# A change to a kernel

A Trainium2 kernel in raw Bass. Each change is traced through the code before it is run; then its result is given, and at the end why.

## The inputs

From the reference program:

~~~python
D_MODEL = 1024
BATCH = 1
SEQ = 256
DEPTH = 1
MLSTM_HEADS = 4
MLSTM_WIDTH = D_MODEL
MLSTM_HEAD_DIM = MLSTM_WIDTH // MLSTM_HEADS
MLSTM_CHUNK = 64
CONV_WIDTH = 4
ATTN_PATTERNS = ((128, 1), (512, 4), (2048, 16))
ATTN_GROUP_HEADS = 4
ATTN_HEAD_DIM = 128
ATTN_HEADS = ATTN_GROUP_HEADS * len(ATTN_PATTERNS)
ATTN_WIDTH = ATTN_HEADS * ATTN_HEAD_DIM
ATTN_OUT_WIDTH = ATTN_GROUP_HEADS * ATTN_HEAD_DIM
ATTN_BLOCK = 128
ALIBI_MAX_BIAS = 8.0
N_EXPERTS = 16
N_EXPERT_GROUPS = 4
EXPERTS_PER_GROUP = N_EXPERTS // N_EXPERT_GROUPS
TOP_K = 2
D_FF_EXPERT = 512
IN_SPLITS = (MLSTM_WIDTH, MLSTM_WIDTH, MLSTM_WIDTH, MLSTM_WIDTH, 2 * MLSTM_HEADS,
             ATTN_WIDTH, ATTN_WIDTH, ATTN_WIDTH, D_MODEL, D_MODEL)
IN_COLS = sum(IN_SPLITS)
EPS = 1e-6
kernel_name = "hybrid_mlstm_dilated_alibi_moe_block"
_drawn_inputs = setup_inputs
def setup_inputs(seed: int = 0) -> dict:
    key = jax.random.key(seed)
    ks = jax.random.split(key, 24)
    nrm = lambda k, shape, s: jax.random.normal(k, shape, jnp.float32) * s
    D, H = D_MODEL, MLSTM_HEADS
    i_b = nrm(ks[5], (DEPTH, H), 0.1)
    f_b = jnp.linspace(3.0, 6.0, H, dtype=jnp.float32)[None, :] + nrm(ks[6], (DEPTH, H), 0.1)
    return {
        "x": nrm(ks[0], (BATCH, SEQ, D), 1.0),
        "c": nrm(ks[1], (BATCH, D), 1.0),
        "ada_w": nrm(ks[2], (DEPTH, D, 6 * D), 0.5 * D ** -0.5),
        "ada_b": nrm(ks[3], (DEPTH, 6 * D), 0.02),
        "w_in": nrm(ks[4], (DEPTH, D, IN_COLS), D ** -0.5),
        "mlstm_conv": nrm(ks[7], (DEPTH, CONV_WIDTH, 2 * MLSTM_WIDTH), CONV_WIDTH ** -0.5),
        "mlstm_gate_b": jnp.concatenate([i_b, f_b], axis=-1),
        "mlstm_norm_g": 1.0 + nrm(ks[8], (DEPTH, MLSTM_WIDTH), 0.02),
        "w_branch_m": nrm(ks[9], (DEPTH, MLSTM_WIDTH, D), MLSTM_WIDTH ** -0.5),
        "w_branch_a": nrm(ks[10], (DEPTH, ATTN_OUT_WIDTH, D), ATTN_OUT_WIDTH ** -0.5),
        "w_out": nrm(ks[11], (DEPTH, D, D), D ** -0.5),
        "router_w": nrm(ks[12], (D, N_EXPERTS), D ** -0.5),
        "router_b": nrm(ks[13], (N_EXPERTS,), 0.01),
        "w_gate_e": nrm(ks[14], (DEPTH, N_EXPERTS, D, D_FF_EXPERT), D ** -0.5),
        "w_up_e": nrm(ks[15], (DEPTH, N_EXPERTS, D, D_FF_EXPERT), D ** -0.5),
        "w_down_e": nrm(ks[16], (DEPTH, N_EXPERTS, D_FF_EXPERT, D), D_FF_EXPERT ** -0.5),
        "norm_mix_g": 1.0 + nrm(ks[17], (DEPTH, D), 0.02),
        "norm_ffn_g": 1.0 + nrm(ks[18], (DEPTH, D), 0.02),
        "final_norm_g": 1.0 + nrm(ks[19], (D,), 0.02),
    }
def setup_inputs(seed=0):
    import zlib
    import numpy as np
    out = dict(_drawn_inputs(seed))
    spreads = {}
    factors = {'mlstm_norm_g': 8.0, 'norm_mix_g': 5.663, 'norm_ffn_g': 2.811, 'final_norm_g': 2.838}
    for name, (base, spread) in spreads.items():
        noise = np.random.default_rng([zlib.crc32(name.encode()), seed]).standard_normal(out[name].shape)
        drawn = base * np.exp(spread * noise) if base else spread * noise
        out[name] = __import__('jax').numpy.asarray(drawn.astype(out[name].dtype))
    for name, factor in factors.items():
        out[name] = (out[name] * factor).astype(out[name].dtype)
    return out
~~~

## The kernel

This version passes the check below. Parts that the changes do not touch are left out, as marked.

~~~python
import math
from contextlib import ExitStack
import concourse.bass as bass
from concourse import mybir
ALU = mybir.AluOpType
ACT = mybir.ActivationFunctionType
F32 = mybir.dt.float32
F32R = mybir.dt.float32r
I32 = mybir.dt.int32
AX_X = mybir.AxisListType.X
P = 128
D = 1024
KT = D // P
T = 256
TT = T // P
NB = 512
KB = 4
EPS = 1e-6
NEG = -1e30
MH, MD = 4, 256
AH, AD, AG = 12, 128, 3
AM = AH // AG
PATTERNS = ((128, 1), (512, 4), (2048, 16))
NE, FF = 16, 512
GROUPS, PER = 4, 4
SLOTS = 64
VISITS = T // SLOTS
# ... lines 28 to 40 left out
GROUP_LIST = IN_GROUPS + [("bm", 0, True), ("bm", NB, True), ("ba", 0, True), ("ba", NB, True),
                          ("wo", 0, False), ("wo", NB, False)]
EARLY = 3
BLOCKS = [(_g, _h * KB, _h == 0, _h == 1) for _h in range(2) for _g in range(EARLY)]
# ... lines 45 to 49 left out
NBLK = len(BLOCKS)
BLK_IN = 2 * len(IN_GROUPS)
AHEAD = RING - 1
CONV_AT = {3: (0, 0), 4: (0, 1), 5: (1, 0), 6: (1, 1), 7: (2, 0), 8: (3, 0), 9: (3, 1), 10: (2, 1)}
# ... lines 54 to 65 left out
ADA_FIRST = 8
# ... lines 67 to 70 left out
STREAM = ([("ada", a) for a in (0, 1, 4, 5)] + [("w", 0), ("w", 1), ("ada", 2), ("ada", 3), ("w", 2)]
          + [("ada", 6), ("ada", 7), ("w", 3)])
for _s in range(2, NBLK):
    if _s + AHEAD < NBLK:
        STREAM.append(("w", _s + AHEAD))
# ... lines 76 to 84 stand in the diff
        ctx.enter_context(nc.sbuf_tensor("arena", [P, (nc.sbuf_usable_end - base) // 4 - 32], F32))
        K = 1024
        def at(name, kib, shape, dt=F32):
            return nc.alloc_sbuf_tensor_at(name, shape, dt, offset=base + int(kib * K))
        small_at = [192 * K]
        def small(name, shape, dt=F32):
            n = 4
            for s in shape[1:]:
                n *= s
            t = nc.alloc_sbuf_tensor_at(name, shape, dt, offset=base + small_at[0])
            small_at[0] += (n + 31) // 32 * 32
            assert base + small_at[0] <= nc.sbuf_usable_end - 256, (name, small_at[0])
            return t
        def sem(name):
            return ctx.enter_context(nc.semaphore(name))
# ... lines 100 to 122 left out
        ha_lo = at("ha_lo", 160, [P, AM, T], F32R)
        h_m = at("h_m", 164, [P, TT, D])
# ... lines 125 to 149 stand in the diff
        neg_tri = small("neg_tri", [P, P])
        turned = small("turned", [P, AG, 384])
        dist = small("dist", [P, T])
        masks = small("masks", [P, AG, T])
        bias_a = small("bias_a", [P, T])
        slot_id = bias_a[:, 0:SLOTS]
# ... lines 156 to 163 left out
        st = small("st", [P, 40])
# ... lines 165 to 171 left out
        am = small("am", [P, 8])
        rw = small("rw", [P, KT, NE])
        rb = small("rb", [P, NE])
# ... lines 175 to 180 stand in the diff
        x_loaded, c_loaded, rows_loaded, small_loaded, bias_loaded = (sem(n) for n in (
            "x_loaded", "c_loaded", "rows_loaded", "small_loaded", "bias_loaded"))
        raw_loaded = [sem(f"raw_loaded{i}") for i in range(RAW)]
        ada_done, ada_turned = sem("ada_done"), sem("ada_turned")
        hi_ready, lo_ready, block_done = sem("hi_ready"), sem("lo_ready"), sem("block_done")
        evac_act, evac_dve = sem("evac_act"), sem("evac_dve")
        consts_ready, acc_zero = sem("consts_ready"), sem("acc_zero")
        pool_step, act_step, dve_step = sem("pool_step"), sem("act_step"), sem("dve_step")
# ... lines 189 to 200 stand in the diff
            pe, act, dve = order["pe"], order["act"], order["dve"]
            pe += ["x_t", "vec_t", "mod_col0"]
            act += ["c_silu", "x_ss", "x_sqrt", "x_up", "u_hi0"]
            dve += ["x_var", "x_norm", "vec", "chan0", "u_f32_0", "u_lo0"]
            for s in range(NBLK):
# ... lines 206 to 252 left out
                if s in BCAST_AT:
                    i = BCAST_AT[s]
                    pe.append(f"bcast{i}"); act.append(f"mod{i}")
                if s in (LAST_BLOCK[23], LAST_BLOCK[24]):
# ... lines 257 to 269 stand in the diff
        where = {n: (e, i + 1) for e, names in order.items() for i, n in enumerate(names)}
        made = {"pe": 0, "act": 0, "dve": 0}
        def after(eng, *events):
            for e in events:
                engine, count = where[e]
                eng.wait_ge(side_sem[engine], count)
        def event(ins, name):
            engine, count = where[name]
            made[engine] += 1
            assert made[engine] == count, (name, made[engine], count)
            ins.then_inc(side_sem[engine], 1)
        def stepper(eng, s):
            count = [0]
            def step(ins):
                count[0] += 1
                ins.then_inc(s, 1)
                eng.wait_ge(s, count[0])
# ... lines 287 to 293 left out
        def evacuated(eng, g):
# ... lines 295 to 298 left out
            eng.wait_ge(evac_dve if e == "dve" else evac_act, groups.index(g) + 1)
# ... lines 300 to 303 left out
        def used_up(eng, item):
            kind, n = item
            if kind == "w":
                eng.wait_ge(lo_ready, n + 1)
            elif n in ADA_PE:
                eng.wait_ge(ada_turned, ADA_PE.index(n) + 1)
            else:
                eng.wait_ge(ada_done, ada_count(n))
# ... lines 312 to 327 left out
        def _(sp):
            sp.dma_start(cs[:], A["c"].rearrange("b (p k) -> (b p) k", k=KT)).then_inc(c_loaded, 16)
            sp.dma_start(x_in[:], A["x"][0].rearrange("(t p) n -> p t n", p=P)).then_inc(x_loaded, 16)
            for n, item in enumerate(STREAM):
                if n >= RAW:
                    used_up(sp, STREAM[n - RAW])
                sp.dma_start(raw[n % RAW][:], block_source(item)).then_inc(raw_loaded[n % RAW], 16)
                if item == ("w", EARLY + 1):
                    sp.wait_ge(acc_zero, 1)
                    sp.dma_start(mod[0:1, :, :], A["ada_b"][0:1, 2 * D:6 * D].rearrange("a (m n) -> a m n", m=4)
                                 ).then_inc(bias_loaded, 16)
                if item == ("w", BLK_IN + 4):
# ... lines 340 to 392 stand in the diff
            step = stepper(pool, pool_step)
# ... lines 394 to 403 left out
            nc.gpsimd.memset(mod[:], 0.0).then_inc(acc_zero, 1)
            after(pool, "a_prob3")
            nc.gpsimd.iota(slot_id, pattern=[[1, SLOTS]], base=0, channel_multiplier=0,
# ... lines 407 to 412 stand in the diff
            step = stepper(act, act_step)
            def split_hi(b):
                src = raw_here(act, ("w", b))
                if b >= RING:
                    act.wait_ge(block_done, b - RING + 1)
                nc.scalar.copy(hi[b % RING][:], src[:]).then_inc(hi_ready, 1)
# ... lines 419 to 421 left out
            act.dma_start(rows[80:96, :], A["ada_b"][0, 0:2 * D].rearrange("(c p) -> c p", p=P)).then_inc(rows_loaded, 16)
# ... lines 423 to 431 left out
            act.dma_start(gate_b[:], A["mlstm_gate_b"][0:1, :].broadcast_to([P, IF_N])).then_inc(small_loaded, 16)
            act.dma_start(rw[:], A["router_w"].rearrange("(k p) n -> p k n", p=P)).then_inc(small_loaded, 16)
            act.dma_start(rb[:], A["router_b"].rearrange("(a n) -> a n", a=1).broadcast_to([P, NE])).then_inc(small_loaded, 16)
# ... lines 435 to 446 left out
            for s in range(NBLK):
# ... lines 448 to 453 left out
                if s in CONV_AT:
                    gq, half = CONV_AT[s]
                    act.wait_ge(block_done, LAST_BLOCK[gq] + 1)
                    for c in range(2 * half, 2 * half + 2):
                        ins = A_(qk_m[:, 4 * gq + c, :], ps[banks_of(gq)[half]][:, (c % 2) * T:(c % 2 + 1) * T], ACT.Copy,
                                 scale=vec[:, 3 * 16 + 4 * gq + c:3 * 16 + 4 * gq + c + 1])
# ... lines 460 to 543 left out
                if s in (LAST_BLOCK[23], LAST_BLOCK[24]):
                    j = s - LAST_BLOCK[23]
                    half = slice(KB * j, KB * (j + 1))
# ... lines 547 to 566 left out
            event(A_(st[:, 24:26], st[:, 24:26], ACT.Sqrt), "x1_sqrt")
# ... lines 568 to 611 stand in the diff
            step = stepper(dve, dve_step)
# ... lines 613 to 618 left out
            def ada(a):
# ... lines 620 to 625 left out
                col = (a // 2) * NB
                dst = acc_a[:, col:col + NB] if a < ADA_FIRST else (
                    mod[:, (col - 2 * D) // D, (col % D):(col % D) + NB])
                for k in range(KB):
                    kk = KB * (a % 2) + k
# ... lines 631 to 639 left out
            def inv_rms(ss, var, name):
                event(V.tensor_scalar(var, ss, 1.0 / D, EPS, ALU.mult, ALU.add), name)
# ... lines 642 to 649 left out
            def modulate(j, bank):
# ... lines 651 to 655 left out
                half = slice(KB * j, KB * (j + 1))
# ... lines 657 to 679 left out
            for s in range(NBLK):
# ... lines 681 to 692 left out
                if s in CONV_AT:
                    gq, half = CONV_AT[s]
                    after(dve, f"conv{s}")
                    for back in (1, 2, 3):
                        for c in range(2 * half, 2 * half + 2):
                            tap = (3 - back) * 16 + 4 * gq + c
                            src = ps[banks_of(gq)[half]][:, (c % 2) * T:(c % 2 + 1) * T]
                            dst = qk_m[:, 4 * gq + c, back:T]
# ... lines 701 to 707 left out
                kind, col, _ = GROUP_LIST[g]
                banks = banks_of(g)
                if end and kind in ("bm", "ba", "wo") and s < NBLK - 1:
                    dve.wait_ge(block_done, s + 1)
# ... lines 712 to 717 left out
                if end and kind == "ba":
# ... lines 719 to 724 left out
                    half = slice(KB * j, KB * (j + 1))
# ... lines 726 to 729 left out
                if end and kind == "wo":
                    j = col // NB
                    if j == 0:
# ... lines 733 to 741 left out
                        V.memset(slot_tab[:, :, VISITS * NE:VISITS * NE + 2], -1.0)
                        V.memset(comb_tab[:, :, VISITS * NE:VISITS * NE + 2], 0.0)
                        for j in range(NE):
# ... lines 745 to 752 stand in the diff
                                after(dve, "wo_t0")
                            else:
                                dve.wait_ge(block_done, s + 1)
# ... lines 756 to 945 left out
            for t in range(TT):
                ins = V.tensor_tensor(slot_tab[:, t, 0:VISITS * NE].rearrange("p (v e) -> p v e", e=NE),
# ... lines 948 to 1008 stand in the diff
            pe.wait_ge(consts_ready, 2)
            def ada_pe(a):
                src = raw_here(pe, ("ada", a))
                for c in range(KB):
                    n = (a // 2) * KB + c
                    for k in range(KB):
                        kk = KB * (a % 2) + k
# ... lines 1016 to 1218 left out
            for t in range(TT):
                after(pe, f"x1_1_t{t}")
                for k in range(KB):
                    ins = tr(ps[6 + t][:, k * P:(k + 1) * P], x_res[:, t, NB + k * P:NB + (k + 1) * P], ident[:])
                event(ins, f"x1_turn1_t{t}")
            for t in range(TT):
# ... lines 1225 to 1234 stand in the diff
            mm(ps[4][:, 0:NE], tri_lt, pick[:, 0, :], start=True, stop=True)
            mm(ps[4][:, NE:2 * NE], ones[:], pick[:, 0, :], start=True, stop=False)
# ... lines 1237 to 1317 stand in the diff
        "w_out", "router_w", "router_b", "w_gate_e", "w_up_e", "w_down_e", "norm_mix_g", "norm_ffn_g", "final_norm_g"]
# ... lines 1319 to 1335 left out
~~~

## The check

Each version is built for the chip and then run in the instruction-level simulator with its race detector on. The run must end, and the outputs must be finite and agree with the reference within bounds. A version can fail by a data race, a semaphore race, a deadlock, NaN or inf, wrong values, a read of memory that it has not written, or a refusal by the build. The simulator fills memory that was never written with NaN and refuses most reads of bytes that still belong to an earlier tile.

## Change 1, to the kernel above

~~~diff
--- before.py
+++ after.py
@@ -76,9 +76,11 @@
     if _s in ADA_AT:
         STREAM.append(("ada", ADA_AT[_s]))
 POS = {item: n for n, item in enumerate(STREAM)}
-CHUNKS = 8
-PAIR_CHUNKS = (("gate", 0), ("up", 0), ("gate", 1), ("up", 1), ("down", 0), ("down", 1))
-BODY = 8
+QUADS = NE // 4
+PAIRS = NE // 2
+RSLOTS = 16
+PARTS = [(matrix, half) for matrix in ("gate", "up", "down") for half in range(2)]
+NPART = len(PARTS)
 def build(nc, A, out):
     with ExitStack() as ctx:
         base = (nc.sbuf_base + 63) // 64 * 64
@@ -125,25 +127,30 @@
         x_res = at("x_res", 164, [P, TT, D])
         mod = at("mod", 172, [P, 4, D])
         ha_f32 = at("ha_f32", 188, [P, AM, T])
-        ring = [at(f"ring{i}", k, [P, KT * FF]) for i, k in enumerate((80, 140, 104, 0, 16, 32, 48, 64))]
+        ring = [at(f"ring{i}", k, [P, KB * FF]) for i, k in enumerate(
+            (80, 88, 140, 148, 104, 112, 0, 8, 16, 24, 40, 64, 48, 72, 32, 56))]
         scratch = at("scratch", 96, [P, TT, D])
+        xg_lo = at("xg_lo", 96, [P, TT, D], F32R)
         x_hat = at("x_hat", 120, [P, TT, D])
+        xe_t = at("xe_t", 120, [P, KT, 4 * SLOTS])
         x_res_t = [at("x_res_t0", 160, [P, KB, T]), at("x_res_t1", 128, [P, KB, T])]
+        xg_hi = at("xg_hi", 128, [P, TT, D], F32R)
+        result = at("result", 128, [P, TT, D])
+        sg = at("sg", 136, [P, FF])
         squares = at("squares", 138, [P, NB])
-        xe_t = at("xe_t", 128, [P, KT, 2 * SLOTS])
-        y_e = at("y_e", 132, [P, D])
-        he = at("he", 136, [P, FF])
-        sg = at("sg", 138, [P, FF])
+        he = at("he", 138, [P, FF])
         rt = at("rt", 156, [P, 16, TT, NE])
-        zeros = at("zeros", 158, [P, NB])
-        onehot = at("onehot", 160, [P, TT, 2 * SLOTS])
-        he_t = at("he_t", 161, [P, 2, FF // P, SLOTS])
-        scat = [at("scat0", 176, [P, T + 2]), at("scat1", 188, [P, T + 2])]
+        onehot = at("onehot", 160, [P, TT, 4 * SLOTS], F32R)
+        he_t = at("he_t", 162, [P, FF // P, 2 * SLOTS])
+        y_hi_e = at("y_hi_e", 164, [P, D], F32R)
+        y_lo_e = at("y_lo_e", 168, [P, D], F32R)
+        y_e = at("y_e", 172, [P, D])
+        scat = [at("scat0", 176, [P, T], F32R), at("scat1", 177, [P, T], F32R)]
         slot_off = at("slot_off", 178, [P, VISITS, NE])
         rw_scaled = at("rw_scaled", 179, [P, KT, NE])
         slot_tab = at("slot_tab", 189.5, [P, TT, VISITS * NE + 2])
         comb_tab = at("comb_tab", 190.25, [P, TT, VISITS * NE + 2])
-        fin_g = at("fin_g", 172, [P, D])
+        fin_g = at("fin_g", 180, [P, D])
         ident = small("ident", [P, P])
         ones = small("ones", [P, P])
         tri_le = small("tri_le", [P, P])
@@ -175,6 +182,7 @@
         ffn_col = small("ffn_col", [P, 2, KT])
         logit_shift = small("logit_shift", [P, NE])
         w_pair = small("w_pair", [P, TT, 2])
+        w_slot = small("w_slot", [P, 2])
         many = small("many", [P, 2])
         many_i = small("many_i", [P, 2], I32)
         ps = [ctx.enter_context(nc.psum_tensor(f"ps{i}", [P, 512], F32)) for i in range(8)]
@@ -189,12 +197,13 @@
         pe_side, act_side, dve_side = sem("pe_side"), sem("act_side"), sem("dve_side")
         qk_ready = sem("qk_ready")
         x_again, fin_loaded = sem("x_again"), sem("fin_loaded")
-        ring_loaded = [sem(f"ring_loaded{i}") for i in range(CHUNKS)]
-        onehot_ready, slots_turned, gathered, xe_ready, scat_ready = (sem(n) for n in (
-            "onehot_ready", "slots_turned", "gathered", "xe_ready", "scat_ready"))
-        gate_up_half = sem("gate_up_half")
-        gate_up_done, sg_ready, he_ready, he_turned, he_t_ready, down_done, y_ready = (sem(n) for n in (
-            "gate_up_done", "sg_ready", "he_ready", "he_turned", "he_t_ready", "down_done", "y_ready"))
+        ring_loaded = [sem(f"ring_loaded{i}") for i in range(RSLOTS)]
+        group_used = sem("group_used")
+        lo_split = sem("lo_split")
+        onehot_ready, slots_turned, gathered, xe_act, xe_dve, scat_ready, scattered = (sem(n) for n in (
+            "onehot_ready", "slots_turned", "gathered", "xe_act", "xe_dve", "scat_ready", "scattered"))
+        sg_ready, he_ready, he_turned, he_t_ready, y_out, y_hi_ready, y_split = (sem(n) for n in (
+            "sg_ready", "he_ready", "he_turned", "he_t_ready", "y_out", "y_hi_ready", "y_split"))
         moe_done, out_ready, stored = (sem(n) for n in ("moe_done", "out_ready", "stored"))
         order = {"pe": [], "act": [], "dve": []}
         def plan():
@@ -257,13 +266,13 @@
                     j = s - LAST_BLOCK[23]
                     dve.append(f"y_f32_{j}"); act.append(f"y_hi{j}"); dve.append(f"y_lo{j}")
                 if s == LAST_BLOCK[25]:
-                    dve += ["x1_0", "zero"]; act.append("x1_ss0")
+                    dve += ["x1_0"]; act.append("x1_ss0")
                 if s == LAST_BLOCK[25] + 1:
                     pe.append("x1_turn0"); act.append("x1_turned0")
             pe += ["wo_t0", "x1_turn1_t0", "x1_turn1_t1", "logits", "rank_sums"]
-            act += ["x1_ss1_t0", "x1_turned1_t0", "x1_ss1_t1", "x1_turned1_t1", "x1_sqrt", "scores", "x_hat"]
+            act += ["x1_ss1_t0", "x1_turned1_t0", "x1_ss1_t1", "x1_turned1_t1", "x1_sqrt", "scores", "x_hat0", "x_hat1"]
             dve += ["x1_1_t0", "x1_1_t1", "x1_var", "x1_rms", "logits_all", "picked", "ranks", "many",
-                    "x2_t0", "x2_t1", "x2_var0", "x2_var1"]
+                    "x2_var0", "x2_var1"]
             act += ["x2_ss0", "x2_sqrt0", "x2_ss1", "x2_sqrt1"]
         plan()
         side_sem = {"pe": pe_side, "act": act_side, "dve": dve_side}
@@ -340,53 +349,43 @@
                     after(sp, "hm_t1")
                     sp.dma_start(x_res[:], A["x"][0].rearrange("(t p) n -> p t n", p=P)).then_inc(x_again, 16)
             matrices = {"gate": A["w_gate_e"][0], "up": A["w_up_e"][0], "down": A["w_down_e"][0]}
-            per_pair = len(PAIR_CHUNKS)
-            def load_half(c, h):
-                matrix, m = PAIR_CHUNKS[c % per_pair]
-                w = matrices[matrix][(2 * (c // per_pair) + m) % NE].rearrange("(k p) n -> p k n", p=P)
+            def load(slot, p, part, e):
+                matrix, half = PARTS[part]
+                w = matrices[matrix][(2 * p + e) % NE].rearrange("(k p) n -> p k n", p=P)
                 k = w.shape[1] // 2
-                dst = ring[c % CHUNKS][:].rearrange("p (k n) -> p k n", k=2 * k)
-                sp.dma_start(dst[:, h * k:(h + 1) * k, :], w[:, h * k:(h + 1) * k, :]).then_inc(ring_loaded[c % CHUNKS], 16)
-            def load_chunk(c):
-                load_half(c, 0)
-                load_half(c, 1)
-            def refill(v, js):
-                for j in js:
-                    matrix, m = PAIR_CHUNKS[j % per_pair]
-                    n = NE * v + (2 * (j // per_pair) + m + 1)
-                    if matrix == "down":
-                        sp.wait_ge(down_done, n)
-                        load_chunk(CHUNKS + j)
-                    elif matrix == "gate":
-                        for h, used in enumerate((gate_up_half, gate_up_done)):
-                            sp.wait_ge(used, n)
-                            load_half(CHUNKS + j, h)
-                            load_half(CHUNKS + j + 1, h)
+                sp.dma_start(ring[slot][:].rearrange("p (k n) -> p k n", k=k), w[:, half * k:(half + 1) * k, :]
+                             ).then_inc(ring_loaded[slot], 16)
+            def load_group(g):
+                for e in range(2):
+                    load((2 * g + e) % RSLOTS, g // NPART, g % NPART, e)
             sp.wait_ge(block_done, BLK_IN + 4)
-            load_chunk(0)
-            load_chunk(1)
+            load_group(0)
+            load_group(1)
             after(sp, "y_lo1")
-            load_chunk(2)
-            for n in range(2):
-                used_up(sp, STREAM[-1])
-                load_chunk(3 + n)
-            sp.wait_ge(block_done, NBLK)
-            for c in range(5, CHUNKS):
-                load_chunk(c)
+            load_group(2)
+            used_up(sp, STREAM[-1])
+            load_group(3)
+            load_group(4)
+            for g in range(5, 8):
+                sp.wait_ge(block_done, NBLK - 7 + g)
+                load_group(g)
             after(sp, "x1_1_t1")
             sp.dma_start(fin_g[:], A["final_norm_g"].rearrange("(a n) -> a n", a=1).broadcast_to([P, D])).then_inc(fin_loaded, 16)
-            per_visit = 3 * NE
-            refill(0, range(per_visit - CHUNKS))
+            for g in range(RSLOTS // 2, PAIRS * NPART):
+                sp.wait_ge(group_used, g - RSLOTS // 2 + 1)
+                load_group(g)
             after(sp, "many")
             again = sp.value_load(many_i[0:1, 0:1], min_val=0, max_val=1)
             with sp.If(again == 1):
-                refill(0, range(per_visit - CHUNKS, per_visit))
-                with sp.Fori(1, VISITS - 1) as v:
-                    refill(v, range(per_visit))
-                refill(VISITS - 1, range(per_visit - CHUNKS))
+                with sp.Fori(0, VISITS - 1) as v:
+                    for p in range(PAIRS):
+                        sp.wait_ge(group_used, PAIRS * NPART * v + (PAIRS * NPART + p * NPART))
+                        for part in range(NPART):
+                            for e in range(2):
+                                load(2 * part + e, p, part, e)
             for t in range(TT):
                 sp.wait_ge(out_ready, t + 1)
-                sp.dma_start(out[0, t * P:(t + 1) * P, :], scratch[:, t, :]).then_inc(stored, 16)
+                sp.dma_start(out[0, t * P:(t + 1) * P, :], result[:, t, :]).then_inc(stored, 16)
             sp.wait_ge(stored, 16 * TT)
         @block.gpsimd
         def _(pool):
@@ -407,6 +406,10 @@
                            allow_small_or_imprecise_dtypes=True).then_inc(consts_ready, 1)
             nc.gpsimd.affine_select(out=tri_lt, in_=ones[:], compare_op=ALU.is_ge, fill=0.0, base=-1,
                                     pattern=[[1, P]], channel_multiplier=-1).then_inc(consts_ready, 1)
+            for t in range(TT):
+                after(pool, f"x_hat{t}")
+                nc.gpsimd.tensor_tensor(xg_lo[:, t, :], x_hat[:, t, :], xg_hi[:, t, :].bitcast(F32), ALU.subtract
+                                        ).then_inc(lo_split, 1)
         @block.scalar
         def _(act):
             A_ = nc.scalar.activation
@@ -568,44 +571,62 @@
             after(act, "logits_all")
             event(A_(rt[:, 0], rt[:, 1], ACT.Sigmoid), "scores")
             for t in range(TT):
-                ins = A_(x_hat[:, t, :], x_res[:, t, :], ACT.Copy, scale=st[:, 14 + t:15 + t])
-            event(ins, "x_hat")
-            after(act, "zero", "x1_turned1_t1")
-            for h in range(2):
-                ins = nc.scalar.copy(y_e[:, h * NB:(h + 1) * NB], zeros[:])
-            ins.then_inc(y_ready, 1)
-            def work_pair(i, q):
-                p, n = BODY // 2 * i + q, BODY * i + 2 * q
-                for j in range(2):
-                    act.wait_ge(gathered, 2 * p + (j + 1))
-                    for k in range(KB):
-                        kk = KB * j + k
-                        ins = A_(xe_t[:, kk, :], ps[5 + 2 * j][:, k * P:(k + 1) * P], ACT.Identity,
-                                 scale=ffn_col[:, 1, kk:kk + 1], bias=ffn_col[:, 0, kk:kk + 1])
-                    ins.then_inc(xe_ready, 1)
-                for s in range(2):
-                    act.wait_ge(gate_up_done, n + (s + 1))
-                    rows_s, rows_g = slice(64 * s, 64 * s + 64), slice(64 * (1 - s), 64 * (1 - s) + 64)
-                    A_(sg[rows_s, :], ps[4 + s][rows_g, :], ACT.Silu).then_inc(sg_ready, 1)
-                for s in range(2):
-                    act.wait_ge(he_turned, n + (s + 1))
-                    nc.scalar.copy(he_t[:, s], ps[6 - s][:, 0:FF // P * SLOTS].rearrange("p (k s) -> p k s", k=FF // P)
-                                   ).then_inc(he_t_ready, 1)
-            with act.Fori(0, NE // BODY) as i:
-                for q in range(BODY // 2):
-                    work_pair(i, q)
+                A_(xg_hi[:, t, :], x_res[:, t, :], ACT.Copy, scale=st[:, 14 + t:15 + t])
+                event(A_(x_hat[:, t, :], x_res[:, t, :], ACT.Copy, scale=st[:, 14 + t:15 + t]), f"x_hat{t}")
+            def fill_xe(kb, cols, bank):
+                for kk in (2 * kb, 2 * kb + 1):
+                    ins = A_(xe_t[:, kk, 0:cols], ps[bank][:, (kk % 2) * T:(kk % 2) * T + cols], ACT.Identity,
+                             scale=ffn_col[:, 1, kk:kk + 1], bias=ffn_col[:, 0, kk:kk + 1])
+                ins.then_inc(xe_act, 1)
+            def gate_silu(n):
+                act.wait_ge(group_used, n * NPART + 2)
+                A_(sg[:], ps[4][:], ACT.Silu).then_inc(sg_ready, 1)
+            def turn_out(n):
+                act.wait_ge(he_turned, n + 1)
+                nc.scalar.copy(he_t[:], ps[6][:].rearrange("p (k s) -> p k s", k=FF // P)).then_inc(he_t_ready, 1)
+            def round_y(n):
+                act.wait_ge(y_out, 2 * n + 2)
+                nc.scalar.copy(y_hi_e[:], y_e[:]).then_inc(y_hi_ready, 1)
+            for kb in (0, 2):
+                act.wait_ge(gathered, kb + 1)
+                fill_xe(kb, 4 * SLOTS, 7)
+            for p in range(PAIRS):
+                if p:
+                    round_y(p - 1)
+                gate_silu(p)
+                turn_out(p)
+                if p % 2 and p < PAIRS - 1:
+                    for kb in (0, 2):
+                        act.wait_ge(gathered, 4 * (p // 2 + 1) + kb + 1)
+                        fill_xe(kb, 4 * SLOTS, 4)
             after(act, "many")
             again = act.value_load(many_i[0:1, 0:1], min_val=0, max_val=1)
             with act.If(again == 1):
-                with act.Fori(NE // BODY, VISITS * NE // BODY) as i:
-                    for q in range(BODY // 2):
-                        work_pair(i, q)
+                with act.Fori(0, (VISITS - 1) * PAIRS) as i:
+                    act.wait_ge(y_out, 2 * i + 2 * PAIRS)
+                    nc.scalar.copy(y_hi_e[:], y_e[:]).then_inc(y_hi_ready, 1)
+                    for kb in (0, 2):
+                        act.wait_ge(gathered, 4 * i + (4 * QUADS + kb + 1))
+                        fill_xe(kb, 2 * SLOTS, 7)
+                    act.wait_ge(group_used, NPART * i + (NPART * PAIRS + 2))
+                    A_(sg[:], ps[4][:], ACT.Silu).then_inc(sg_ready, 1)
+                    act.wait_ge(he_turned, i + (PAIRS + 1))
+                    nc.scalar.copy(he_t[:], ps[6][:].rearrange("p (k s) -> p k s", k=FF // P)).then_inc(he_t_ready, 1)
+                act.wait_ge(y_out, 2 * VISITS * PAIRS)
+                nc.scalar.copy(y_hi_e[:], y_e[:]).then_inc(y_hi_ready, 1)
+            with act.If(again == 0):
+                round_y(PAIRS - 1)
             A_(st[:, 31:32], st[:, 2:3], ACT.Sqrt)
             for t in range(TT):
-                after(act, f"x2_t{t}")
-                event(A_(x_hat[:, t, :], x_res[:, t, :], ACT.Square, accum_out=st[:, 16 + t:17 + t]), f"x2_ss{t}")
+                act.wait_ge(moe_done, t + 1)
+                for h in range(2):
+                    ins = A_(squares[:], ps[2 * t + h][:], ACT.Square, scale=1.0 / 32.0,
+                             accum_out=st[:, 16 + 2 * t + h:17 + 2 * t + h])
+                    if h == 0:
+                        step(ins)
+                event(ins, f"x2_ss{t}")
                 after(act, f"x2_var{t}")
-                event(A_(st[:, 20 + t:21 + t], st[:, 18 + t:19 + t], ACT.Sqrt), f"x2_sqrt{t}")
+                event(A_(st[:, 32 + t:33 + t], st[:, 20 + t:21 + t], ACT.Sqrt), f"x2_sqrt{t}")
         @block.vector
         def _(dve):
             V = nc.vector
@@ -745,8 +766,6 @@
                             V.memset(ramp[:, j:j + 1], float(NE - j))
                         for v in range(VISITS):
                             V.memset(slot_off[:, v, :], -1.0 - v * SLOTS)
-                        V.memset(scat[1][:], 0.0).then_inc(scat_ready, 1)
-                        event(V.memset(zeros[:], 0.0), "zero")
                     else:
                         for t in range(TT):
                             if t == 0:
@@ -948,61 +967,97 @@
                                       rt[:, R, t, :].unsqueeze(1).broadcast_to([P, VISITS, NE]), slot_off[:], ALU.add)
             event(ins, "ranks")
             after(dve, "ranks")
-            def build_onehot(p):
-                V.tensor_copy(w_pair[:], comb_tab[:, :, bass.ds(2 * p, 2)])
+            def build_onehot(q):
                 for t in range(TT):
-                    for s in range(2):
-                        ins = V.tensor_scalar(onehot[:, t, s * SLOTS:(s + 1) * SLOTS], slot_id,
-                                              slot_tab[:, t, bass.ds(2 * p + s, 1)], None, ALU.is_equal)
+                    ins = V.tensor_tensor(
+                        onehot[:, t, :].rearrange("p (e s) -> p e s", e=4),
+                        slot_id.unsqueeze(1).broadcast_to([P, 4, SLOTS]),
+                        slot_tab[:, t, 4 * q:4 * q + 4].unsqueeze(2).broadcast_to([P, 4, SLOTS]), ALU.is_equal)
                 ins.then_inc(onehot_ready, 1)
-            def evacuate_slots(p, side):
-                dve.wait_ge(slots_turned, p + 1)
-                V.tensor_copy(scat[side][:], ps[6][:, 0:T + 2]).then_inc(scat_ready, 1)
-            def weigh(n, s, side):
-                dve.wait_ge(sg_ready, n + (s + 1))
-                rows_s = slice(64 * s, 64 * s + 64)
-                V.scalar_tensor_tensor(out=he[rows_s, :], in0=ps[4 + s][rows_s, :], scalar=scat[side][rows_s, T + s:T + s + 1],
-                                       in1=sg[rows_s, :], op0=ALU.mult, op1=ALU.mult).then_inc(he_ready, 1)
-            def work_pair(i, q):
-                p, n = BODY // 2 * i + q, BODY * i + 2 * q
-                evacuate_slots(p, q % 2)
-                dve.wait_ge(scat_ready, p + 2)
-                weigh(n, 0, q % 2)
-                build_onehot(p + 1)
-                weigh(n, 1, q % 2)
+            def fill_xe(kb, cols, bank):
+                for kk in (2 * kb, 2 * kb + 1):
+                    ins = V.tensor_scalar(xe_t[:, kk, 0:cols], ps[bank][:, (kk % 2) * T:(kk % 2) * T + cols],
+                                          ffn_col[:, 1, kk:kk + 1], ffn_col[:, 0, kk:kk + 1], ALU.mult, ALU.add)
+                ins.then_inc(xe_dve, 1)
+            def gate_y():
+                for h in range(2):
+                    ins = V.tensor_tensor(y_e[:, h * NB:(h + 1) * NB], ps[6 + h][:], mod[:, 3, h * NB:(h + 1) * NB], ALU.mult)
+                    ins.then_inc(y_out, 1)
+            def split_y():
+                V.tensor_tensor(y_lo_e[:], y_e[:], y_hi_e[:].bitcast(F32), ALU.subtract).then_inc(y_split, 1)
+            def take_slots(side):
+                V.tensor_copy(scat[side][:], ps[7][:, 0:T])
                 for s in range(2):
-                    dve.wait_ge(down_done, n + (s + 1))
-                    for h in range(2):
-                        ins = V.tensor_copy(y_e[64 * s:64 * s + 64, h * NB:(h + 1) * NB],
-                                            ps[7 if s == 0 else 4][64 * h:64 * h + 64, :])
-                    ins.then_inc(y_ready, 1)
+                    rows_s = slice(64 * s, 64 * s + 64)
+                    ins = V.tensor_copy(w_slot[rows_s, side:side + 1], ps[7][rows_s, T + s:T + s + 1])
+                ins.then_inc(scat_ready, 1)
+            def weigh(side):
+                V.scalar_tensor_tensor(out=he[:], in0=ps[5][:], scalar=w_slot[:, side:side + 1], in1=sg[:],
+                                       op0=ALU.mult, op1=ALU.mult).then_inc(he_ready, 1)
             dve.wait_ge(consts_ready, 6)
             build_onehot(0)
             event(V.tensor_scalar(many_i[:, 0:1], many[:, 0:1], float(SLOTS), None, ALU.is_gt), "many")
-            with dve.Fori(0, NE // BODY) as i:
-                for q in range(BODY // 2):
-                    work_pair(i, q)
+            for kb in (1, 3):
+                dve.wait_ge(gathered, kb + 1)
+                fill_xe(kb, 4 * SLOTS, 5)
+            for p in range(PAIRS):
+                if p:
+                    dve.wait_ge(group_used, p * NPART)
+                    gate_y()
+                    dve.wait_ge(y_hi_ready, p)
+                    split_y()
+                dve.wait_ge(slots_turned, p + 1)
+                take_slots(p % 2)
+                if p % 2 and p < PAIRS - 1:
+                    build_onehot(p // 2 + 1)
+                dve.wait_ge(scat_ready, p + 1)
+                dve.wait_ge(sg_ready, p + 1)
+                dve.wait_ge(group_used, p * NPART + 4)
+                weigh(p % 2)
+                if p % 2 and p < PAIRS - 1:
+                    for kb in (1, 3):
+                        dve.wait_ge(gathered, 4 * (p // 2 + 1) + kb + 1)
+                        fill_xe(kb, 4 * SLOTS, 5)
+            dve.wait_ge(group_used, PAIRS * NPART)
+            gate_y()
             after(dve, "many")
             again = dve.value_load(many_i[0:1, 0:1], min_val=0, max_val=1)
+            dve.wait_ge(y_hi_ready, PAIRS)
+            split_y()
             with dve.If(again == 1):
-                with dve.Fori(NE // BODY, VISITS * NE // BODY) as i:
-                    for q in range(BODY // 2):
-                        work_pair(i, q)
-            for t in range(TT):
-                dve.wait_ge(moe_done, t + 1)
+                with dve.Fori(0, (VISITS - 1) * PAIRS) as i:
+                    V.tensor_copy(w_pair[:], comb_tab[:, :, bass.ds(2 * i + NE, 2)])
+                    for t in range(TT):
+                        for s in range(2):
+                            ins = V.tensor_scalar(onehot[:, t, s * SLOTS:(s + 1) * SLOTS], slot_id,
+                                                  slot_tab[:, t, bass.ds(2 * i + (NE + s), 1)], None, ALU.is_equal)
+                    ins.then_inc(onehot_ready, 1)
+                    for kb in (1, 3):
+                        dve.wait_ge(gathered, 4 * i + (4 * QUADS + kb + 1))
+                        fill_xe(kb, 2 * SLOTS, 5)
+                    dve.wait_ge(scattered, i + 1)
+                    dve.wait_ge(slots_turned, i + (PAIRS + 1))
+                    take_slots(1)
+                    dve.wait_ge(scat_ready, i + (PAIRS + 1))
+                    dve.wait_ge(sg_ready, i + (PAIRS + 1))
+                    dve.wait_ge(group_used, NPART * i + (NPART * PAIRS + 4))
+                    weigh(1)
+                    dve.wait_ge(group_used, NPART * i + (NPART * PAIRS + NPART))
+                    gate_y()
+                    dve.wait_ge(y_hi_ready, i + (PAIRS + 1))
+                    split_y()
+            dve.wait_ge(fin_loaded, 16)
+            for t in range(TT):
+                after(dve, f"x2_ss{t}")
+                event(V.tensor_scalar(st[:, 20 + t:21 + t], st[:, 16 + 2 * t:17 + 2 * t], st[:, 17 + 2 * t:18 + 2 * t], EPS,
+                                      ALU.add, ALU.add), f"x2_var{t}")
+                after(dve, f"x2_sqrt{t}")
+                step(V.reciprocal(st[:, 34 + t:35 + t], st[:, 32 + t:33 + t]))
                 for h in range(2):
-                    ins = V.tensor_tensor(scratch[:, t, h * NB:(h + 1) * NB], ps[2 * t + h][:],
-                                          mod[:, 3, h * NB:(h + 1) * NB], ALU.mult)
-                step(ins)
-                event(V.tensor_tensor(x_res[:, t, :], x_res[:, t, :], scratch[:, t, :], ALU.add), f"x2_t{t}")
-            dve.wait_ge(fin_loaded, 16)
-            for t in range(TT):
-                after(dve, f"x2_ss{t}")
-                inv_rms(st[:, 16 + t:17 + t], st[:, 18 + t:19 + t], f"x2_var{t}")
-                after(dve, f"x2_sqrt{t}")
-                step(V.reciprocal(st[:, 22 + t:23 + t], st[:, 20 + t:21 + t]))
-                V.scalar_tensor_tensor(out=scratch[:, t, :], in0=x_res[:, t, :], scalar=st[:, 22 + t:23 + t],
-                                       in1=fin_g[:], op0=ALU.mult, op1=ALU.mult).then_inc(out_ready, 1)
+                    ins = V.scalar_tensor_tensor(out=result[:, t, h * NB:(h + 1) * NB], in0=ps[2 * t + h][:],
+                                                 scalar=st[:, 34 + t:35 + t], in1=fin_g[:, h * NB:(h + 1) * NB],
+                                                 op0=ALU.mult, op1=ALU.mult)
+                ins.then_inc(out_ready, 1)
         @block.tensor
         def _(pe):
             mm, tr = nc.tensor.matmul, nc.tensor.transpose
@@ -1225,10 +1280,13 @@
                 after(pe, f"x1_turned1_t{t}")
                 ins = logits(t, 1)
             event(ins, "logits")
-            after(pe, "zero", "logits_all")
+            def start_sums(t, h):
+                mm(ps[2 * t + h][:], ident[:], x_res[:, t, h * NB:(h + 1) * NB], start=True, stop=False, skip_group_check=True)
+            after(pe, "logits_all")
             evacuated(pe, 26)
-            for b in range(3):
-                mm(ps[b][:], zeros[:, 0:P], zeros[:], start=True, stop=False, skip_group_check=True)
+            start_sums(0, 0)
+            start_sums(0, 1)
+            start_sums(1, 0)
             after(pe, "picked")
             pe.wait_ge(consts_ready, 6)
             pick = rt[:, 9]
@@ -1237,81 +1295,128 @@
             mm(ps[4][:, NE:2 * NE], tri_lt, pick[:, 1, :], start=False, stop=True)
             mm(ps[4][:, 2 * NE:3 * NE], ones[:], pick[:, 0, :], start=True, stop=False)
             event(mm(ps[4][:, 2 * NE:3 * NE], ones[:], pick[:, 1, :], start=False, stop=True), "rank_sums")
-            mm(ps[3][:], zeros[:, 0:P], zeros[:], start=True, stop=False, skip_group_check=True)
-            def turn_slots():
+            start_sums(1, 1)
+            def gather_part(kb, cols, bank):
+                for kk in (2 * kb, 2 * kb + 1):
+                    dst = ps[bank][:, (kk % 2) * T:(kk % 2) * T + cols]
+                    for n, (x, t) in enumerate(((xg_hi, 0), (xg_lo, 0), (xg_hi, 1), (xg_lo, 1))):
+                        ins = mm(dst, x[:, t, kk * P:(kk + 1) * P], onehot[:, t, 0:cols],
+                                 start=(kk % 2 == 0 and n == 0), stop=(n == 3), skip_group_check=True)
+                ins.then_inc(gathered, 1)
+            def gate_or_up(bank, half, slots, col):
+                for k in range(KB):
+                    kk = KB * half + k
+                    for s in range(2):
+                        w = ring[slots[s]][:].rearrange("p (k n) -> p k n", k=KB)
+                        ins = mm(ps[bank][64 * s:64 * s + 64, :], xe_t[:, kk, col + s * SLOTS:col + (s + 1) * SLOTS], w[:, k, :],
+                                 start=(kk == 0), stop=(kk == KT - 1))
+                ins.then_inc(group_used, 1)
+            def down(half, slots):
+                for k in range(2):
+                    kk = 2 * half + k
+                    for h in range(2):
+                        for s in range(2):
+                            w = ring[slots[s]][:].rearrange("p (k n) -> p k n", k=2)
+                            ins = mm(ps[6 + h][64 * s:64 * s + 64, :], he_t[:, kk, s * SLOTS:(s + 1) * SLOTS],
+                                     w[:, k, h * NB:(h + 1) * NB], start=(kk == 0), stop=(kk == FF // P - 1))
+                ins.then_inc(group_used, 1)
+            def turn_slots(col, weights):
                 for t in range(TT):
-                    tr(ps[6][:, t * P:(t + 1) * P], onehot[:, t, :], ident[:])
+                    tr(ps[7][:, t * P:(t + 1) * P], onehot[:, t, col:col + 2 * SLOTS].bitcast(F32), ident[:])
                 for t in range(TT):
-                    ins = mm(ps[6][:, T:T + 2], onehot[:, t, :], w_pair[:, t, :], start=(t == 0), stop=(t == TT - 1))
+                    ins = mm(ps[7][:, T:T + 2], onehot[:, t, col:col + 2 * SLOTS].bitcast(F32), weights[:, t, :],
+                             start=(t == 0), stop=(t == TT - 1))
                 ins.then_inc(slots_turned, 1)
-            def gather(j):
-                for k in range(KB):
-                    for t in range(TT):
-                        ins = mm(ps[5 + 2 * j][:, k * P:(k + 1) * P], x_hat[:, t, (KB * j + k) * P:(KB * j + k + 1) * P],
-                                 onehot[:, t, :], start=(t == 0), stop=(t == TT - 1))
-                ins.then_inc(gathered, 1)
+            def turn_he():
+                for k in range(FF // P):
+                    ins = tr(ps[6][:, k * P:(k + 1) * P], he[:, k * P:(k + 1) * P], ident[:])
+                ins.then_inc(he_turned, 1)
             def scatter(side, t):
                 for h in range(2):
-                    ins = mm(ps[2 * t + h][:], scat[side][:, t * P:(t + 1) * P], y_e[:, h * NB:(h + 1) * NB],
-                             start=False, stop=False, skip_group_check=True)
+                    for y in (y_hi_e, y_lo_e):
+                        ins = mm(ps[2 * t + h][:], scat[side][:, t * P:(t + 1) * P], y[:, h * NB:(h + 1) * NB],
+                                 start=False, stop=False, skip_group_check=True)
                 return ins
-            def chunk(i, q, matrix, m, k):
-                c = len(PAIR_CHUNKS) * q + PAIR_CHUNKS.index((matrix, m))
-                pe.wait_ge(ring_loaded[c % CHUNKS], 32 * (3 * BODY // CHUNKS) * i + 32 * (c // CHUNKS + 1))
-                return ring[c % CHUNKS][:].rearrange("p (k n) -> p k n", k=k)
-            def gate_up(i, q, s):
-                w_gate, w_up = chunk(i, q, "gate", s, KT), chunk(i, q, "up", s, KT)
-                up, gate = ps[4 + s][64 * s:64 * s + 64, :], ps[4 + s][64 * (1 - s):64 * (1 - s) + 64, :]
-                for k in range(KT):
-                    x = xe_t[:, k, s * SLOTS:(s + 1) * SLOTS]
-                    mm(gate, x, w_gate[:, k, :], start=(k == 0), stop=(k == KT - 1))
-                    ins = mm(up, x, w_up[:, k, :], start=(k == 0), stop=(k == KT - 1))
-                    if k == KT // 2 - 1:
-                        ins.then_inc(gate_up_half, 1)
-                ins.then_inc(gate_up_done, 1)
-            def turn_he(n, s):
-                pe.wait_ge(he_ready, n + (s + 1))
-                half = slice(64 * s, 64 * s + 64)
-                for k in range(FF // P):
-                    ins = mm(ps[6 - s][:, k * SLOTS:(k + 1) * SLOTS], he[half, k * P:(k + 1) * P], ident[half, half],
-                             start=True, stop=True)
-                ins.then_inc(he_turned, 1)
-            def down(i, q, n, s):
-                pe.wait_ge(he_t_ready, n + (s + 1))
-                w_down = chunk(i, q, "down", s, FF // P)
-                for k in range(FF // P):
-                    for h in range(2):
-                        ins = mm(ps[7 if s == 0 else 4][64 * h:64 * h + 64, :], he_t[:, s, k, :], w_down[:, k, h * NB:(h + 1) * NB],
-                                 start=(k == 0), stop=(k == FF // P - 1))
-                ins.then_inc(down_done, 1)
-            def work_pair(i, q):
-                p, n = BODY // 2 * i + q, BODY * i + 2 * q
-                pe.wait_ge(onehot_ready, p + 1)
-                gather(0)
-                pe.wait_ge(y_ready, n + 1)
-                gather(1)
-                turn_slots()
-                scatter((q + 1) % 2, 0)
-                pe.wait_ge(xe_ready, 2 * p + 2)
-                gate_up(i, q, 0)
-                gate_up(i, q, 1)
-                turn_he(n, 0)
-                scatter((q + 1) % 2, 1)
-                turn_he(n, 1)
-                down(i, q, n, 0)
-                down(i, q, n, 1)
-            after(pe, "x_hat")
-            with pe.Fori(0, NE // BODY) as i:
-                for q in range(BODY // 2):
-                    work_pair(i, q)
+            def group_slots(g):
+                slots = [(2 * g + e) % RSLOTS for e in range(2)]
+                for e in range(2):
+                    pe.wait_ge(ring_loaded[slots[e]], 16 * ((2 * g + e) // RSLOTS + 1))
+                return slots
+            pe.wait_ge(lo_split, TT)
+            pe.wait_ge(onehot_ready, 1)
+            gather_part(0, 4 * SLOTS, 7)
+            gather_part(1, 4 * SLOTS, 5)
+            pe.wait_ge(xe_act, 1)
+            gather_part(2, 4 * SLOTS, 7)
+            pe.wait_ge(xe_dve, 1)
+            gather_part(3, 4 * SLOTS, 5)
+            for p in range(PAIRS):
+                col = (p % 2) * 2 * SLOTS
+                for half in range(2):
+                    if p % 2 == 0:
+                        pe.wait_ge(xe_act, 2 * (p // 2) + (half + 1 if p == 0 else 2))
+                        pe.wait_ge(xe_dve, 2 * (p // 2) + (half + 1 if p == 0 else 2))
+                    else:
+                        pe.wait_ge(sg_ready, p)
+                    gate_or_up(4, half, group_slots(p * NPART + half), col)
+                pe.wait_ge(y_out, 2 * p)
+                turn_slots(col, comb_tab[:, :, 2 * p:2 * p + 2])
+                if p:
+                    pe.wait_ge(he_ready, p)
+                for half in range(2):
+                    gate_or_up(5, half, group_slots(p * NPART + 2 + half), col)
+                if p:
+                    pe.wait_ge(y_split, p)
+                    pe.wait_ge(scat_ready, p)
+                    scatter((p - 1) % 2, 0)
+                pe.wait_ge(he_ready, p + 1)
+                turn_he()
+                if p:
+                    scatter((p - 1) % 2, 1)
+                if p % 2 and p < PAIRS - 1:
+                    q = p // 2 + 1
+                    pe.wait_ge(onehot_ready, q + 1)
+                    pe.wait_ge(sg_ready, p + 1)
+                    gather_part(0, 4 * SLOTS, 4)
+                    gather_part(1, 4 * SLOTS, 5)
+                    pe.wait_ge(xe_act, 2 * q + 1)
+                    gather_part(2, 4 * SLOTS, 4)
+                    pe.wait_ge(xe_dve, 2 * q + 1)
+                    gather_part(3, 4 * SLOTS, 5)
+                pe.wait_ge(scat_ready, p + 1)
+                pe.wait_ge(he_t_ready, p + 1)
+                for half in range(2):
+                    down(half, group_slots(p * NPART + 4 + half))
             after(pe, "many")
             again = pe.value_load(many_i[0:1, 0:1], min_val=0, max_val=1)
             with pe.If(again == 1):
-                with pe.Fori(NE // BODY, VISITS * NE // BODY) as i:
-                    for q in range(BODY // 2):
-                        work_pair(i, q)
-                pe.wait_ge(y_ready, VISITS * NE + 1)
-            pe.wait_ge(y_ready, NE + 1)
+                with pe.Fori(0, (VISITS - 1) * PAIRS) as i:
+                    pe.wait_ge(y_split, i + PAIRS)
+                    pe.wait_ge(scat_ready, i + PAIRS)
+                    scatter(1, 0)
+                    scatter(1, 1).then_inc(scattered, 1)
+                    pe.wait_ge(onehot_ready, i + (QUADS + 1))
+                    for kb in range(4):
+                        if kb > 1:
+                            pe.wait_ge(xe_act if kb == 2 else xe_dve, 2 * i + (2 * QUADS + 1))
+                        gather_part(kb, 2 * SLOTS, 5 if kb % 2 else 7)
+                    pe.wait_ge(xe_act, 2 * i + (2 * QUADS + 2))
+                    pe.wait_ge(xe_dve, 2 * i + (2 * QUADS + 2))
+                    for e in range(2 * NPART):
+                        pe.wait_ge(ring_loaded[e], 16 * i + 16 * (PAIRS * NPART * 2 // RSLOTS + 1))
+                    for half in range(2):
+                        gate_or_up(4, half, (2 * half, 2 * half + 1), 0)
+                    turn_slots(0, w_pair)
+                    for half in range(2):
+                        gate_or_up(5, half, (4 + 2 * half, 5 + 2 * half), 0)
+                    pe.wait_ge(he_ready, i + (PAIRS + 1))
+                    turn_he()
+                    pe.wait_ge(scat_ready, i + (PAIRS + 1))
+                    pe.wait_ge(he_t_ready, i + (PAIRS + 1))
+                    for half in range(2):
+                        down(half, (8 + 2 * half, 9 + 2 * half))
+                pe.wait_ge(y_split, VISITS * PAIRS)
+            pe.wait_ge(y_split, PAIRS)
             for t in range(TT):
                 scatter(1, t).then_inc(moe_done, 1)
 _INS = ["x", "c", "ada_w", "ada_b", "w_in", "mlstm_conv", "mlstm_gate_b", "mlstm_norm_g", "w_branch_m", "w_branch_a",
~~~

### Trace

1. The diff in order.
 - Constants: chunks become QUADS=4, PAIRS=8, RSLOTS=16 and six PARTS.
 - Layout: sixteen 8 KiB ring slots; new `xg_hi`, `xg_lo`, `result`, `y_hi_e`, `y_lo_e`; `xe_t`, `he`, `sg`, `he_t`, `y_e`, `scat` and `fin_g` move; `zeros` goes; `w_slot` adds 32 bytes of small space.
 - Semaphores: `group_used`, `lo_split`, `xe_act`, `xe_dve`, `y_out`, `y_hi_ready`, `y_split`, `scattered`.
 - Plan: "zero" and the "x2_t" events go, "x_hat" splits in two.
 - SP: loads by group. Pool: subtracts for `xg_lo`.
 - ACT, DVE, PE: a static loop over 8 pairs, then a conditional loop; sums start from `x_res`; the final norm reads PSUM.

2. Early ring loads. Groups 0 to 4 take 80–96, 140–156, 104–120, 0–16 and 16–32 KiB, exactly the bytes of old chunks 0 to 4, behind the same waits (`block_done`, `y_lo1`, `used_up(STREAM[-1])`). Groups 5, 6, 7 take (40,64), (48,72), (32,56), now behind `block_done >= NBLK - 7 + g`. Is each pair free that early? The STREAM start (w0 to w3, then s=2 appending `s + AHEAD`) gives AHEAD=2, RING=3. `evacuated(pe, 26)` and the wo group at index 25 give 27 groups; `j = s - LAST_BLOCK[23]` covering 23 and 24 makes each ba group one block, so NBLK is 52. The last blocks 49, 50, 51 sit in hi/lo slots 1, 2, 0. With hi at 32, 40, 48 and lo at 56, 64, 72, counts 50, 51, 52 free exactly those pairs. The hi/lo addresses are left out, but the ordering fits.

3. Refills. `load_group(g)` waits `group_used >= g-7`, so group g-8, which held the same two slots, has been used. PE waits 16*((2g+e)//16+1): group 0 gives 16, group 8 gives 32, group 47 gives 16*6=96. Each slot has one DMA in flight. PE posts two gate, two up and two down increments per pair, which is NPART=6.

4. Overlays. `xe_t` shares 120–128 with `x_hat`. Can a fill overwrite it before Pool reads? Fills wait `gathered`; PE gathers after `lo_split >= 2`, posted by both Pool subtracts. Closed. `xg_hi` at 128 lies over `x_res_t1`; ACT writes it after `logits_all`, which follows the PE logits. `y_hi_e`/`y_lo_e` (164–172) lie over `x_res`: PE's four `start_sums` precede pair 0's work, and the first `round_y` waits for `y_out` 2, which comes after that down product. ACT's own reads come earlier through `lo_split`. `y_e` covers mod[0], `fin_g` mod[2] (180–184); `gate_y` needs only mod[3] (184–188). The last reader of mod[2] is in left-out lines.

5. First gather. Bank 7 takes kb 0 and 2, bank 5 takes 1 and 3; kb 2 waits `xe_act` 1, kb 3 waits `xe_dve` 1. Each bank starts only on the even kk. The Trainium skill's PSUM page says a first write clears the bits of the whole bank, so the odd half, at other columns, overwrites and then adds. No value is lost. Gate half 0 needs kk 0–3 and waits for both counts at 1; half 1 waits for 2.

6. Pair 0. `turn_slots` overwrites bank 7 after `xe_act` 2; up overwrites bank 5 after `xe_dve` 2. Down writes banks 6 and 7 after `he_t_ready` 1 (ACT has read 6) and `scat_ready` 1 (DVE has read 7).

7. Pair 1. Gate into bank 4 waits `sg_ready` 1. `turn_slots` waits `y_out` 2, so `gate_y` has read both output banks. Up into bank 5 follows `he_ready` 1. The next gather takes bank 4 after `sg_ready` 2 and bank 5 after `he_ready` 2. DVE rebuilds `onehot` after `slots_turned` 2, PE's last use. Pair 2 then waits xe counts of 4: two initial plus two. At pair 7 no gather follows; totals are 8 each.

8. SBUF reuse. Could `sg` be overwritten while `weigh` reads? ACT waits for gate p, which PE issues after `he_ready` p. `he`: DVE waits 6p+4, after `turn_he` of p-1. `y_hi_e`: its rewrite waits `y_out` 2p, after down p-1, after scatter p-2 and its `y_split` wait. `scat[side]`: take p waits `slots_turned` p+1, after scatter p-2. `w_slot` is read after `scat_ready`.

9. Deadlock in pair p: DVE `gate_y` needs down p-1, ACT rounds, DVE splits, PE turns slots after `y_out`, up, scatter after `y_split`, DVE weighs after up, PE turns `he`, ACT copies, down. No step waits backwards. ACT's `round_y(7)` sits inside `If(again == 0)` or the first trip of the other branch; either posts `y_hi_ready` 8, which DVE awaits before its own If.

10. Conditional loop. i=0: SP waits 48, loads slots 0–11; PE waits 112=16*7. `gathered` starts at 17, xe counts at 9, `sg_ready` at 9. `scattered` guards `scat[1]`. i=23: columns 62–63 of `slot_tab`, `y_split` final 32, `y_out` final 64. Consistent.

11. Legality. Pool touches only SBUF. `weigh` and `gate_y` each take one PSUM tensor. F32R operands are written under that type by ACT, Pool or DVE; F32 transposes use bitcast. `comb_tab`, now read directly by PE, is DVE-written; its exact line is left out, but `onehot_ready` follows `ranks`.

12. Finish. Side 1 belongs to pair 7. Banks hold x plus the gated expert sums, since `start_sums` set the bits and scatters use start=False. (x/32)² summed gives the mean over 1024; st columns 16–19, 20–21, 32–35 fit in 40. ACT reads banks before `x2_sqrt`, DVE after it, so no collision. `squares` over `he` follows `moe_done`. `xg_hi`+`xg_lo` and `y_hi_e`+`y_lo_e` keep both parts, with 0/1 one-hot factors.

13. No fault was found on a printed line. The riskiest new access is the earlier overwrite of the hi/lo slots, closed by `sp.wait_ge(block_done, NBLK - 7 + g)`; next is `fin_g` over mod[2], whose readers are unprinted. The forecast is a pass.

Verdict before the run: it passes the check (chance of passing: 80 in 100).

### Result

The version passed the check. It also gave the right result on a Trainium2 chip.

## Why change 1 passed

A near version failed with a data race:

~~~text
PsumBankConflict: PSUM bank conflict (core 0): Activation READ(ps4) and the earlier PE WRITE(ps4) both use PSUM bank 4, partitions 0-31, and nothing orders them: the earlier instruction is PE instruction #2402 and engine Activation is only synchronized with PE instructions through #2389.
Prior Instruction I-4747 :  PE Matmult out=[dt.float32@ps4_set:[[512, 64], [1, 512]]] in=[dt.float32@ring0_84_set+1024:[[2048, 128], [1, 512]], dt.float32@xe_t_103_set+512:[[2048, 128], [1, 64]]] start_tensor_calc=False stop_tensor_calc=False tile_size=(128, 64) tile_position=(0, 0) 
[cut]
~~~

From that version to this one (the hunks that bear on the fault; 8 others are left out):

~~~diff
--- before.py
+++ after.py
@@ -574,7 +574,7 @@
                 A_(xg_hi[:, t, :], x_res[:, t, :], ACT.Copy, scale=st[:, 14 + t:15 + t])
                 event(A_(x_hat[:, t, :], x_res[:, t, :], ACT.Copy, scale=st[:, 14 + t:15 + t]), f"x_hat{t}")
-            def fill_xe(kb, cols):
+            def fill_xe(kb, cols, bank):
                 for kk in (2 * kb, 2 * kb + 1):
-                    ins = A_(xe_t[:, kk, 0:cols], ps[4 + kb % 2][:, (kk % 2) * T:(kk % 2) * T + cols], ACT.Identity,
+                    ins = A_(xe_t[:, kk, 0:cols], ps[bank][:, (kk % 2) * T:(kk % 2) * T + cols], ACT.Identity,
                              scale=ffn_col[:, 1, kk:kk + 1], bias=ffn_col[:, 0, kk:kk + 1])
                 ins.then_inc(xe_act, 1)
@@ -590,5 +590,5 @@
             for kb in (0, 2):
                 act.wait_ge(gathered, kb + 1)
-                fill_xe(kb, 4 * SLOTS)
+                fill_xe(kb, 4 * SLOTS, 7)
             for p in range(PAIRS):
                 if p:
@@ -1297,7 +1297,7 @@
             event(mm(ps[4][:, 2 * NE:3 * NE], ones[:], pick[:, 1, :], start=False, stop=True), "rank_sums")
             start_sums(1, 1)
-            def gather_part(kb, cols):
+            def gather_part(kb, cols, bank):
                 for kk in (2 * kb, 2 * kb + 1):
-                    dst = ps[4 + kb % 2][:, (kk % 2) * T:(kk % 2) * T + cols]
+                    dst = ps[bank][:, (kk % 2) * T:(kk % 2) * T + cols]
                     for n, (x, t) in enumerate(((xg_hi, 0), (xg_lo, 0), (xg_hi, 1), (xg_lo, 1))):
                         ins = mm(dst, x[:, t, kk * P:(kk + 1) * P], onehot[:, t, 0:cols],
@@ -1345,16 +1345,16 @@
             pe.wait_ge(lo_split, TT)
             pe.wait_ge(onehot_ready, 1)
-            gather_part(0, 4 * SLOTS)
-            gather_part(1, 4 * SLOTS)
+            gather_part(0, 4 * SLOTS, 7)
+            gather_part(1, 4 * SLOTS, 5)
             pe.wait_ge(xe_act, 1)
-            gather_part(2, 4 * SLOTS)
+            gather_part(2, 4 * SLOTS, 7)
             pe.wait_ge(xe_dve, 1)
-            gather_part(3, 4 * SLOTS)
+            gather_part(3, 4 * SLOTS, 5)
             for p in range(PAIRS):
                 col = (p % 2) * 2 * SLOTS
                 for half in range(2):
                     if p % 2 == 0:
-                        pe.wait_ge(xe_act, 2 * (p // 2) + half + 1)
-                        pe.wait_ge(xe_dve, 2 * (p // 2) + half + 1)
+                        pe.wait_ge(xe_act, 2 * (p // 2) + (half + 1 if p == 0 else 2))
+                        pe.wait_ge(xe_dve, 2 * (p // 2) + (half + 1 if p == 0 else 2))
                     else:
                         pe.wait_ge(sg_ready, p)
~~~

The place most easily broken is PE's first gate product into `ps[4]` while ACT still copies gathered rows out of a bank.

In the near version ACT's fills for kb 0 and 2 read `ps[4 + kb % 2]`, which is `ps4`, and gate half 0 waited for only `half + 1`, so `xe_act` 1. The second ACT fill could still be reading `ps4`.

The message fits pair 0. The PE write takes `ring0` at +1024 and `xe_t` at +512, which is gate matmul kk=2, s=0. Counting back from #2402, five gate matmuls are 2398 to 2402, and `gather_part(3)`'s eight are 2390 to 2397. So #2389 ends `gather_part(2)`, which `gathered` 3 covers. The cut text hides ACT's instruction; the kb=2 fill is the likely one.

This version puts the first gather in banks 7 and 5, so gate half 0 writes `ps4` while ACT reads `ps7`. Later gathers in the static loop over pairs still use `ps4`, and there `(half + 1 if p == 0 else 2)` makes pair 2 wait for `xe_act` 4, both fills.

The message supplies the rule: two engines on one bank and the same partitions need an order. The Trainium skill's PSUM page agrees, per bank and 32-partition quadrant, and lists a TensorE write against a ScalarE read among the colliding pairs.

The trace in hindsight. Step 5 (first gather in banks 7 and 5) and step 7 ("Pair 2 then waits xe counts of 4") hold the deciding facts. Step 5 does not draw the conclusion that gate half 0 writes bank 4 while ACT's second fill is open. Step 13 names another access as riskiest, the hi/lo slots; the near run points to bank 4.

Recounted and right: 112, 17, 9, 62, 32 and 64. Step 2 infers NBLK 52 and the hi/lo addresses, and step 4 leaves mod[2]'s readers, on left-out lines. The simulator pass settles these for the check, and the correct chip run adds that the result came out right there.

To carry over. When a wait is loosened so that matmuls start after half of a staged copy, check that their output bank is not the one the other half is still read from, for the first trip and for later trips separately.
